# A change to a kernel

A Trainium2 kernel in raw Bass. Each change is traced through the code before it is run; then its result is given, and at the end why.

## The inputs

From the reference program:

~~~python
D_MODEL = 2048
BATCH = 1
SEQ = 256
DEPTH = 1
N_MIXERS = 3
PLE_DIM = 256
NORM_EPS = 1e-6
NEG_INF = -1e30
TINY = 1e-30
Q_BLOCK = 128
N_BUCKETS = 32
BUCKET_MAX_DIST = 2048
N_BIAS_HEADS = 16
LRU_WIDTH = D_MODEL
LRU_BLOCKS = 8
LRU_BLOCK_W = LRU_WIDTH // LRU_BLOCKS
CONV_W = 4
LRU_C = 8.0
DIL_PATTERNS = ((128, 1), (512, 4), (2048, 16))
N_DIL = len(DIL_PATTERNS)
DIL_HEADS = 16
DIL_HEAD_DIM = 64
DIL_WIDTH = DIL_HEADS * DIL_HEAD_DIM
DIL_IN_COLS = N_DIL * 3 * DIL_WIDTH + DIL_WIDTH
NSA_HEADS = 16
NSA_KV_GROUPS = 4
NSA_REP = NSA_HEADS // NSA_KV_GROUPS
NSA_HEAD_DIM = 128
NSA_WIDTH = NSA_HEADS * NSA_HEAD_DIM
NSA_KV_WIDTH = NSA_KV_GROUPS * NSA_HEAD_DIM
CMP_BLOCK = 32
CMP_STRIDE = 16
CMP_HIDDEN = 512
SEL_BLOCK = 64
SEL_TOPK = 16
WIN = 512
SEL_QCHUNK = 16
FORCE_BONUS = 1e4
NSA_SPLITS = (NSA_WIDTH,) + (NSA_KV_WIDTH,) * 6 + (3 * NSA_HEADS, NSA_WIDTH)
NSA_IN_COLS = sum(NSA_SPLITS)
CTX_LEN = 256
GRID_W = 64
D_CONV = D_MODEL // 2
CONV_WIDTH = 31
def setup_inputs(seed=0):
    out = dict(first_inputs(seed))
    for name, value in second_inputs(seed + 1).items():
        if name != "x":
            out[name + "_2"] = value
    return out
def setup_inputs(seed=0):
    import zlib
    import numpy as np
    out = dict(_drawn_inputs(seed))
    spreads = {}
    factors = {'a_b_r': 23.717,
     'a_b_i': 8.0,
     'ctx_2': 8.0,
     'c_ctx_2': 8.0,
     'b_mod_2': 2.765,
     'norm_pre_mix_2': 4.624,
     'norm_post_mix_2': 6.061,
     'norm_pre_mlp_2': 5.13,
     'norm_post_mlp_2': 6.042,
     'conv_dw_b_2': 42.97,
     'conv_ln_g_2': 52.377,
     'conv_ln_b_2': 200.0,
     'hgrn_lb_logits_2': 8.0,
     'hgrn_norm_g_2': 7.763}
    for name, (base, spread) in spreads.items():
        noise = np.random.default_rng([zlib.crc32(name.encode()), seed]).standard_normal(out[name].shape)
        drawn = base * np.exp(spread * noise) if base else spread * noise
        out[name] = jnp.asarray(drawn.astype(out[name].dtype))
    for name, factor in factors.items():
        out[name] = (out[name] * factor).astype(out[name].dtype)
    return out
~~~

## The kernel

This version passes the check below. Parts that the changes do not touch are left out, as marked.

~~~python
from contextlib import ExitStack
import numpy as np
import concourse.bass as bass
from concourse import mybir
F32 = mybir.dt.float32
BF16 = mybir.dt.bfloat16
U8 = mybir.dt.uint8
ALU = mybir.AluOpType
ACT = mybir.ActivationFunctionType
AX_X = mybir.AxisListType.X
P = 128
T = 256
D = 2048
KT = D // P
NF = 4
NB = 4
LA = 3
GBANKS = 4
KB = 256
PARAMS = [
    ("norm_pre", 16), ("norm_post", 16), ("conv_w", 64), ("conv_b", 16), ("b_r", 16), ("b_i", 16),
    ("lam", 16), ("c", 16), ("cc", 16), ("b_mod", 96), ("npm", 16), ("nqm", 16), ("npl", 16),
    ("nql", 16), ("dw_w", 31 * 8), ("dw_b", 8), ("ln_g", 8), ("ln_b", 8), ("lb", 32), ("hng", 8),
]
PCOL = {}
_at = 0
for _n, _w in PARAMS:
    PCOL[_n] = _at
    _at += _w
NPARAM = _at
NCONST = 128 + 4
WEIGHTS = [
    ("a_in", 32), ("a_gates", 4), ("a_out", 16), ("ple_g", 16), ("ple_p", 2), ("mod", 96), ("w_in", 88),
    ("pw", 8), ("hout", 8), ("w_out", 16), ("mlp1", 64), ("mlp2", 64),
]
class Line:
    def __init__(self, sem):
        self.sem, self.n, self.queue, self.seen = sem, 0, [], {}
    def needs(self, waits):
        out = []
        for w in waits:
            if w is not None and self.seen.get(w[0], 0) < w[1]:
                self.seen[w[0]] = w[1]
                out.append(w)
        return out
    def op(self, fn, *waits, inc=True):
        self.queue.append((self.needs(waits), fn, self.sem if inc else None, 1))
        if inc:
            self.n += 1
        return (self.sem, self.n)
    def dma(self, fn, sem, count, *waits):
        self.queue.append((self.needs(waits), fn, sem, 16))
        return (sem, 16 * count)
    def last(self):
        return (self.sem, self.n)
def program(nc, ins, out):
    with ExitStack() as ctx:
        build(nc, ctx, ins, out)
def build(nc, ctx, ins, out):
    def sb(name, shape, dt):
        return ctx.enter_context(nc.sbuf_tensor(name, shape, dt))
    sems = {}
    def sem(name):
        sems[name] = ctx.enter_context(nc.semaphore(name))
        return name
    WF = sb("WF", [P, NF, 2048], F32)
    WH = sb("WH", [P, NB, 2048], BF16)
    WL = sb("WL", [P, NB, 2048], BF16)
    PR = sb("PR", [P, NPARAM], F32)
    CN = sb("CN", [P, NCONST], F32)
    MK = sb("MK", [P, 7, P], U8)
    ONES = sb("ONES", [P, 3, P], F32)
    MOD = sb("MOD", [P, 96], F32)
    MODC = sb("MODC", [P, 32], F32)
    MS = sb("MS", [P, 4], F32)
    SM = sb("SM", [P, 512], F32)
    V4 = sb("V4", [P, KT, 4], BF16)
    AR = sb("AR", [P, 134 * KB], F32)
    bank = [ctx.enter_context(nc.psum_tensor(f"bank{i}", [P, 512], F32)) for i in range(8)]
    DR = nc.dram_tensor("x_kept", (P, KT * T), F32, kind="Internal").ap()
    pe, act, dve, pool, sp = (Line(sem(n)) for n in ("s_pe", "s_act", "s_dve", "s_pool", "s_sp"))
    ring = [sem(f"s_w{i}") for i in range(NF)]
    s_par, s_x, s_c, s_p, s_keep, s_back, s_out = (
        sem(n) for n in ("s_par", "s_x", "s_c", "s_p", "s_keep", "s_back", "s_out"))
    def area(at, tiles, t=T):
        a = AR[:, int(at * KB):int(at * KB) + tiles * t]
        return a.rearrange("p (k t) -> p k t", t=t)
    def split_area(at, tiles):
        a = AR[:, int(at * KB):int(at * KB) + tiles * T].bitcast(BF16)
        return a.rearrange("p (k h t) -> p k h t", h=2, t=T)
    def par(name, i=0, n=1):
        return PR[:, PCOL[name] + i:PCOL[name] + i + n]
    tiny = [0]
    def small(n):
        tiny[0] += n
        assert tiny[0] <= 512
        return SM[:, tiny[0] - n:tiny[0]]
    ident = CN[:, 0:128]
    eps = CN[:, 128:129]
    zero_c = CN[:, 129:130]
    bank_free = [[] for _ in range(8)]
    blocks = []
    def issue(i):
        b = blocks[i]
        w = b["size"]
        src = ins[b["name"]][b["index"]]
        b["landed"] = sp.dma(lambda e, i=i, w=w, src=src: e.dma_start(WF[:, i % NF, 0:w], src),
                             ring[i % NF], i // NF + 1,
                             blocks[i - NF]["split"] if i >= NF else None)
    def split(i):
        b = blocks[i]
        w = b["size"]
        used = blocks[i - NB]["used"] if i >= NB else None
        hi = act.op(lambda e, i=i, w=w: e.activation(WH[:, i % NB, 0:w], WF[:, i % NF, 0:w], ACT.Copy),
                    b["landed"], used)
        b["split"] = dve.op(lambda e, i=i, w=w: e.tensor_tensor(WL[:, i % NB, 0:w], WF[:, i % NF, 0:w],
                                                                 WH[:, i % NB, 0:w], ALU.subtract),
                            hi, used)
    state = {"issued": 0, "split": 0, "at": 0, "bank": 0}
    def advance(upto):
        while state["split"] < min(upto + 1, len(blocks)):
            while state["issued"] < min(state["split"] + NF, len(blocks)):
                issue(state["issued"])
                state["issued"] += 1
            split(state["split"])
            state["split"] += 1
    background = []
    def step(n=1):
        for _ in range(n):
            while background:
                try:
                    next(background[0])
                    break
                except StopIteration:
                    background.pop(0)
    def finish():
        while background:
            step()
    def next_bank():
        g = state["bank"] % GBANKS
        state["bank"] += 1
        return g
    def product(g, tiles, cols, moving, ready, first=True, last=True, used=None, pace=0):
        i = state["at"]
        n = len(tiles)
        N = cols
        tok = None
        for j, (off, kt) in enumerate(tiles):
            w = [blocks[i]["split"], ready[kt] if ready is not None else None]
            if j == 0 and first:
                w += bank_free[g]
            wh = WH[:, i % NB, off:off + P]
            wl = WL[:, i % NB, off:off + P]
            parts = moving(kt)
            for m, (wt, mv, no) in enumerate(((wh, parts[0], N), (wh, parts[1], N), (wl, parts[0], N))):
                if mv is None:
                    continue
                st = first and j == 0 and m == 0
                sp_ = last and j == n - 1 and m == 2
                end = j == n - 1 and m == 2
                o = bank[g][:, 0:mv.free_size()]
                tok = pe.op(lambda e, o=o, wt=wt, mv=mv, st=st, sp_=sp_: e.matmul(
                    o, wt, mv, start=st, stop=sp_, skip_group_check=True), *w, inc=end)
                w = []
            if pace and (j + 1) % pace == 0 and j + 1 < n:
                step()
        if last:
            bank_free[g] = []
        return tok
    def begin():
        advance(state["at"] + LA)
        return blocks[state["at"]]
    def end(tok):
        blocks[state["at"]]["used"] = tok
        state["at"] += 1
    def halves(S):
        return lambda kt: (S[:, kt, 0, :], S[:, kt, 1, :])
    def linear(S, ready, evac, tiles_per_block, kts, pace=8):
        begin()
        toks = []
        for n in range(tiles_per_block):
            g = next_bank()
            tiles = [(kt * P * tiles_per_block + n * P, kt) for kt in range(kts)]
            tok = product(g, tiles, T, halves(S), ready, pace=pace)
            toks.append((g, tok, n))
        end(toks[-1][1])
        for g, tok, n in toks:
            bank_free[g] = evac(n, bank[g][:, 0:T], tok)
        step()
    def mod_block(nt):
        begin()
        g = next_bank()
        tiles = [(kt * P, kt) for kt in range(KT)]
        mv = lambda kt: (V4[:, kt, :], None)
        i = state["at"]
        tok = None
        for j, (off, kt) in enumerate(tiles):
            w = [blocks[i]["split"], v4_ready] + (bank_free[g] if j == 0 else [])
            wh = WH[:, i % NB, off:off + P]
            wl = WL[:, i % NB, off:off + P]
            pe.op(lambda e, g=g, wh=wh, kt=kt, j=j: e.matmul(
                bank[g][:, 0:4], wh, V4[:, kt, :], start=(j == 0), stop=False, skip_group_check=True),
                *w, inc=False)
            tok = pe.op(lambda e, g=g, wl=wl, kt=kt, j=j: e.matmul(
                bank[g][:, 0:2], wl, V4[:, kt, 0:2], start=False, stop=(j == KT - 1), skip_group_check=True),
                inc=(j == KT - 1))
        end(tok)
        a = act.op(lambda e, g=g: e.activation(MS[:, 0:4], bank[g][:, 0:4], ACT.Copy), tok, dve.last())
        bank_free[g] = [a]
        t = dve.op(lambda e, nt=nt: e.scalar_tensor_tensor(
            MOD[:, nt:nt + 1], MS[:, 0:1], MS[:, 2:3], par("b_mod", nt), ALU.add, ALU.add), a, par_in)
        if nt < 32:
            t = dve.op(lambda e, nt=nt: e.scalar_tensor_tensor(
                MODC[:, nt:nt + 1], MS[:, 1:2], MS[:, 3:4], par("b_mod", nt), ALU.add, ALU.add))
        mod_tok[nt] = t
    mod_tok = {}
    def plan(name, index, size=2048):
        blocks.append({"name": name, "index": index, "size": size})
    order = []
    mods = {"early": list(range(32)), "late": list(range(32, 80)), "end": list(range(80, 96))}
    def add(kind, name, i, size=2048):
        order.append((kind, i))
        plan(name, i, size)
    def add_mod(pile, n=1):
        for _ in range(n):
            if mods[pile]:
                add("mod", "mod", mods[pile].pop(0))
    for j in range(8):
        for n in range(2):
            add("xb", "a_in", 2 * j + n)
        if j >= 1:
            add_mod("early")
        if j % 2 == 0 and j >= 2:
            add("gates", "a_gates", j // 2 - 1)
    for j in range(16):
        add("gate", "a_in", 16 + j)
        if j == 1:
            add("gates", "a_gates", 3)
        if j % 2 and j > 1:
            add_mod("early")
    for j in range(16):
        add("aout", "a_out", j)
        add_mod("early")
    while mods["early"]:
        add_mod("early")
    for j in range(2):
        add("plep", "ple_p", j)
    for j in range(16):
        add("pleg", "ple_g", j)
    for part, nts in (("i", range(0, 8)), ("ff", range(8, 16)), ("fb", range(16, 24))):
        for t in nts:
# ... lines 252 to 269 left out
    for j in range(64):
        add("mlp2", "mlp2", j)
    par_in = None
    sp.dma(lambda e: e.dma_start(PR[:, :], ins["params"]), s_par, 1)
    sp.dma(lambda e: e.dma_start(CN[:, :], ins["consts"]), s_par, 2)
    MF = AR[:, 104 * KB:104 * KB + 7 * P].rearrange("p (l t) -> p l t", t=P)
    par_in = sp.dma(lambda e: e.dma_start(MF, ins["masks"]), s_par, 3)
    dve.op(lambda e: e.tensor_copy(MK[:, :, :], MF), par_in)
    XT = area(0, 16)
    x_in = sp.dma(lambda e: e.dma_start(XT, ins["xT"].rearrange("p (k t) -> p k t", t=T)), s_x, 1)
    PT = area(110, 2)
    p_in = sp.dma(lambda e: e.dma_start(PT, ins["pT"].rearrange("p (k t) -> p k t", t=T)), s_p, 1)
    CT = area(112, 16)
    c_in = []
    def load_ctx():
        c_in.append(sp.dma(lambda e: e.dma_start(CT, ins["ctxT"].rearrange("p (k t) -> p k t", t=T)), s_c, 1))
    for i, v in enumerate((1.0 / D, 1.0 / 1024, 1.0 / 128)):
        ones_ok = pool.op(lambda e, i=i, v=v: e.memset(ONES[:, i, :], v))
    TMP = 128
    SQ = [area(TMP, 1)[:, 0, :], area(TMP + 1, 1)[:, 0, :]]
    ACC = area(TMP + 2, 1)[:, 0, :]
    RSTD = [area(TMP + 3, 1)[:, 0, :], area(TMP + 4, 1)[:, 0, :]]
    E0 = area(TMP + 5, 1)[:, 0, :]
    def inv_rms(g, cols, dst, tok, free=()):
        a = act.op(lambda e: e.activation(dst, bank[g][:, 0:cols], ACT.Sqrt, bias=eps), tok, par_in, *free)
        bank_free[g] = [a]
        return dve.op(lambda e: e.reciprocal(dst, dst), a)
    def mean_of(g, which, src, tok, cols=T):
        return pe.op(lambda e: e.matmul(bank[g][:, 0:cols], ONES[:, which, :], src, start=True, stop=True,
                                        skip_group_check=True), tok, ones_ok, *bank_free[g])
    UX = split_area(16, 16)
    UC = split_area(32, 16)
    BIG = area(48, 16)
    def whole_square(src, src_tok, dst_rstd):
        a = act.op(lambda e: e.activation(BIG, src, ACT.Square), src_tok, dve.last())
        r = dve.op(lambda e: e.tensor_reduce(ACC, BIG.rearrange("p k t -> p t k"), AX_X, ALU.add),
                   a, pe.last())
        m = mean_of(7, 0, ACC, r)
        return inv_rms(7, T, dst_rstd, m)
    advance(-1)
    while state["issued"] < NF:
        issue(state["issued"])
        state["issued"] += 1
    load_ctx()
    ux_ready = []
    for k in range(KT):
        a = act.op(lambda e, k=k: e.activation(UX[:, k, 0, :], XT[:, k, :], ACT.Copy, scale=par("norm_pre", k)),
                   x_in, par_in)
        ux_ready.append(dve.op(lambda e, k=k: e.scalar_tensor_tensor(
            UX[:, k, 1, :], XT[:, k, :], par("norm_pre", k), UX[:, k, 0, :], ALU.mult, ALU.subtract),
            a, x_in, par_in))
    RX = RSTD[0]
# ... lines 322 to 326 left out
    for v in range(2):
        a = act.op(lambda e, v=v: e.activation(V4[:, :, v], cf[:, 16 * v:16 * v + 16], ACT.Copy), d)
        v4_ready = dve.op(lambda e, v=v: e.tensor_tensor(V4[:, :, 2 + v], cf[:, 16 * v:16 * v + 16], V4[:, :, v],
                                                         ALU.subtract), a)
    lam = par("lam", 0, 16)
    nl, al, el, sl, s2, ql, nsp, psp = (small(16) for _ in range(8))
    def chain(fn, *w):
        return dve.op(fn, dve.last(), *w)
    chain(lambda e: e.tensor_scalar(nl, lam, -1.0, None, ALU.mult), par_in)
    t = chain(lambda e: e.tensor_tensor(al, nl, lam, ALU.max))
    t = act.op(lambda e: e.activation(el, al, ACT.Exp, scale=-1.0), t)
    chain(lambda e: e.tensor_scalar(sl, el, 2.0, None, ALU.add), t)
    chain(lambda e: e.reciprocal(sl, sl))
    chain(lambda e: e.tensor_tensor(sl, sl, el, ALU.mult))
    chain(lambda e: e.tensor_tensor(s2, sl, sl, ALU.mult))
    chain(lambda e: e.tensor_scalar(ql, s2, 1.0 / 17, None, ALU.mult))
    for k in range(7, 0, -1):
        chain(lambda e, k=k: e.scalar_tensor_tensor(ql, ql, 1.0 / (2 * k + 1), s2, ALU.add, ALU.mult))
    chain(lambda e: e.scalar_tensor_tensor(ql, ql, 1.0, sl, ALU.add, ALU.mult))
    chain(lambda e: e.tensor_scalar(nl, nl, 0.0, None, ALU.max))
    chain(lambda e: e.scalar_tensor_tensor(ql, ql, 2.0, nl, ALU.mult, ALU.add))
    chain(lambda e: e.tensor_scalar(nsp, ql, -8.0, None, ALU.mult))
    sp_tok = chain(lambda e: e.tensor_scalar(psp, ql, 8.0, None, ALU.mult))
    lb, oml, lm, le = small(16), small(16), small(16), small(32)
    l4 = PR[:, PCOL["lb"]:PCOL["lb"] + 32].rearrange("p (d n k) -> p d n k", d=2, n=2)
# ... lines 352 to 354 left out
    chain(lambda e: e.tensor_tensor(lm3, l4[:, :, 0, :], l4[:, :, 1, :], ALU.max), par_in)
    chain(lambda e: e.tensor_tensor(le4[:, :, 0, :], l4[:, :, 0, :], lm3, ALU.subtract))
    t = chain(lambda e: e.tensor_tensor(le4[:, :, 1, :], l4[:, :, 1, :], lm3, ALU.subtract))
    t = act.op(lambda e: e.activation(le, le, ACT.Exp), t)
    chain(lambda e: e.tensor_tensor(lb3, le4[:, :, 0, :], le4[:, :, 1, :], ALU.add), t)
# ... lines 360 to 365 left out
    H = area(64, 16)
    XB = area(80, 2)
    GT = area(82, 4)
    YS = split_area(88, 16)
# ... lines 370 to 372 left out
    def conv4(ft, ps, tok):
# ... lines 374 to 383 left out
        xc_ready[ft] = dve.op(lambda e: e.tensor_tensor(XCs[:, ft % 8, 1, :], xc, XCs[:, ft % 8, 0, :],
                                                        ALU.subtract), h)
        return [a]
    def recurrence(g):
        fts = [4 * g + k for k in range(4)]
        for k, ft in enumerate(fts):
            act.op(lambda e, k=k, ft=ft: e.activation(AA[:, k, :], RR[:, k, :], ACT.Exp, scale=nsp[:, ft:ft + 1]),
                   act.last(), sp_tok, rec_done.get(g - 1))
        for k, ft in enumerate(fts):
            a = act.op(lambda e, k=k, ft=ft: e.activation(RR[:, k, :], RR[:, k, :], ACT.Tanh,
                                                          scale=psp[:, ft:ft + 1]))
# ... lines 395 to 402 left out
        yield
        for k, ft in enumerate(fts):
            d2 = dve.op(lambda e, k=k, ft=ft: e.tensor_tensor_scan(H[:, ft, :], AA[:, k, :], II[:, k, :], 0.0,
                                                                   ALU.mult, ALU.add), d)
# ... lines 407 to 409 left out
    def gates(g):
        begin()
        toks = []
        for b in range(2):
            for ri in range(2):
                for n in range(2):
                    gk = next_bank()
                    tiles = [(((b * 2 + ri) * 2 + k) * T + n * P, k) for k in range(2)]
                    f0 = 4 * g + 2 * b
                    mv = lambda k, f0=f0: (XCs[:, (f0 + k) % 8, 0, :], XCs[:, (f0 + k) % 8, 1, :])
                    tok = product(gk, tiles, T, mv, {k: xc_ready[f0 + k] for k in range(2)})
                    ft = f0 + n
                    dst = (RR if ri == 0 else II)[:, ft % 4, :]
                    bias = par("b_r" if ri == 0 else "b_i", ft)
                    a = act.op(lambda e, dst=dst, gk=gk, bias=bias: e.activation(
                        dst, bank[gk][:, 0:T], ACT.Sigmoid, bias=bias), tok, rec_done.get(g - 1))
# ... lines 426 to 430 left out
    def gate_evac(ft, ps, tok):
        z, s = GT[:, ft % 2, :], GT[:, 2 + ft % 2, :]
        prev = ys_ready.get(ft - 2)
        d = dve.op(lambda e: e.tensor_tensor(z, ps, RX, ALU.mult), tok, prev)
        a = act.op(lambda e: e.activation(s, z, ACT.Sigmoid), d, prev)
        d2 = dve.op(lambda e: e.tensor_tensor(z, z, s, ALU.mult), a)
        d2 = dve.op(lambda e: e.tensor_tensor(z, z, H[:, ft, :], ALU.mult), d2, h_tok[ft])
        a = act.op(lambda e: e.activation(YS[:, ft, 0, :], z, ACT.Copy), d2)
        ys_ready[ft] = dve.op(lambda e: e.tensor_tensor(YS[:, ft, 1, :], z, YS[:, ft, 0, :], ALU.subtract), a)
        return [d]
    sq_tok = {}
    def square_in(ft, src, tok, last=15):
# ... lines 443 to 455 left out
    def scaled_out(YO, scale, scale_tok, fresh):
        def evac(ft, ps, tok):
            y = YO[:, ft, :]
            act.op(lambda e: e.activation(y, ps, ACT.Copy, scale=scale(ft)), tok, scale_tok(ft), *fresh)
            return [square_in(ft, ps, tok)]
        return evac
    def stat(dst):
        m = mean_of(7, 0, ACC, sq_tok["acc"])
        return inv_rms(7, T, dst, m, [dve.last()])
    def add_normed(X, YO, rs, rs_tok, k, w=1, *waits):
        d = dve.op(lambda e: e.tensor_tensor(YO[:, k:k + w, :], YO[:, k:k + w, :], rs_b(rs, w), ALU.mult),
                   rs_tok, act.last(), *waits)
        return dve.op(lambda e: e.tensor_tensor(X[:, k:k + w, :], X[:, k:k + w, :], YO[:, k:k + w, :], ALU.add), d)
    def rs_b(rs, w):
        return bass.AP(tensor=rs.tensor, offset=rs.offset, ap=[rs.ap[0], [0, w], [1, T]])
    def modulated(S, X, gsc, sh, rs, rs_tok, m_tok, ready, fresh, k, tmp):
        t = tmp[:, k % 2, :]
        d = dve.op(lambda e: e.scalar_tensor_tensor(t, X[:, k, :], gsc[:, k:k + 1], rs, ALU.mult, ALU.mult),
                   rs_tok, m_tok, *fresh)
        a = act.op(lambda e: e.activation(S[:, k, 0, :], t, ACT.Identity, bias=sh(k)), d, *fresh)
        ready.append(dve.op(lambda e: e.scalar_tensor_tensor(S[:, k, 1, :], t, sh(k), S[:, k, 0, :], ALU.add,
                                                             ALU.subtract), a))
    aout_tok = {}
    YO = area(48, 16)
    aout_evac = None
    DS = split_area(88, 16)
    PP = area(64, 16)
    PS = split_area(44, 2)
# ... lines 484 to 493 left out
    TM = area(106, 2)
    RC = RSTD[1]
# ... lines 496 to 498 left out
    CV, CO = area(0, 8), area(8, 8)
    CS = split_area(48, 8)
    SGH = area(32, 16)
    Y1 = area(0, 16)
    OH = split_area(56, 8)
# ... lines 504 to 506 left out
    UM = split_area(48, 16)
    MID = split_area(64, 64)
# ... lines 509 to 525 left out
    BIGC = area(16, 16)
    def blocks_of(X, m):
        return X.rearrange("p (n two m) -> p n two m", two=2, m=m)
    def totals(Tt):
        return Tt.rearrange("p (n two) -> p n two", two=2)
    def spread(Tt, which, m):
        v = totals(Tt)[:, :, which]
        return bass.AP(tensor=v.tensor, offset=v.offset, ap=[v.ap[0], v.ap[1], [0, m]])
    def flat(X):
        return X.rearrange("p k t -> p (k t)")
    def ctx_states():
# ... lines 537 to 560 left out
        TK = [AR[:, 64 * KB:67 * KB], AR[:, 72 * KB:75 * KB]]
        s_tok = {}
        for h in range(8):
            for st in range(2):
                c = slice(h * T + st * P, h * T + st * P + P)
                for x, (src, bk) in enumerate(((flat(Vc), 4), (KF, 4), (KBk, 5))):
                    o = bank[bk][:, (x % 2) * 256 + st * P:(x % 2) * 256 + st * P + P]
                    tt = pe.op(lambda e, o=o, s=src[:, c]: e.transpose(o, s, ident), kdone, par_in,
                               *bank_free[4], *bank_free[5])
# ... lines 570 to 575 left out
            for x in range(2):
                for st in range(2):
                    o = bank[6][:, x * P:x * P + P]
                    l = tk[:, 256 + 256 * x + st * P:256 + 256 * x + st * P + P]
                    r = tk[:, st * P:st * P + P]
                    s_tok[h] = pe.op(lambda e, o=o, l=l, r=r, st=st: e.matmul(
                        o, l, r, start=(st == 0), stop=(st == 1), skip_group_check=True), a2, *bank_free[6])
            a = act.op(lambda e, h=h: e.activation(S0[:, h, :, :], bank[6][:, 0:256].rearrange(
                "p (d v) -> p d v", d=2), ACT.Copy), s_tok[h], kdone)
# ... lines 585 to 587 left out
    def alternating(X, quad0, m, head):
        start = X.offset + head * T + quad0 * P
        ap = [[2 * m, 64 // m], [512 + m, 2]]
        if m > 1:
            ap.append([1, m])
        return bass.AP(tensor=X.tensor, offset=start, ap=[X.ap[0]] + ap)
    def hgrn_pair(pr):
        h0 = 2 * pr
        KK = AR[:, 56 * KB:60 * KB]
        QQ = AR[:, 60 * KB:64 * KB]
        KD = AR[:, 64 * KB:66 * KB]
        S = AR[:, 66 * KB:70 * KB]
        TT = AR[:, 70 * KB:76 * KB]
        XK = [AR[:, 76 * KB:78 * KB], AR[:, 78 * KB:80 * KB]]
# ... lines 602 to 613 left out
        for h in range(2):
            for st in range(2):
                o = bank[6][:, (2 * h + st) * P:(2 * h + st + 1) * P]
                t = pe.op(lambda e, o=o, s=v[:, h * T + st * P:h * T + st * P + P]: e.transpose(o, s, ident),
                          *start, *bank_free[6], par_in)
        vt = act.op(lambda e: e.activation(v, bank[6][:, :], ACT.Copy), t)
        bank_free[6] = [vt]
        yield
        S4 = S.rearrange("p (quad x) -> p quad x", quad=4)
        sd = bass.AP(tensor=S.tensor, offset=S.offset, ap=[S.ap[0], [3 * 256, 2], [1, 256]])
        for qd in range(2):
            for h in range(2):
                o = bank[4][:, (2 * qd + h) * P:(2 * qd + h + 1) * P]
                c = slice(h * T + qd * P, h * T + qd * P + P)
                t = pe.op(lambda e, o=o, l=KD[:, c], r=q[:, c]: e.matmul(o, l, r, start=True, stop=True,
                                                                         skip_group_check=True),
                          d, *bank_free[4])
        sdiag = act.op(lambda e: e.activation(sd, bank[4][:, :].rearrange("p (a x) -> p a x", a=2), ACT.Copy),
# ... lines 632 to 634 left out
        tf, tb = f, b
        at = 0
        m = 1
        level = 0
# ... lines 639 to 641 left out
        while m < P:
# ... lines 643 to 647 left out
            for qd in range(2):
                for h in range(2):
                    o = bank[bk][:, (2 * qd + h) * P:(2 * qd + h + 1) * P]
                    l = xk[:, h * T + qd * P:h * T + qd * P + P]
                    r = alternating(QQ, qd, m, h)
                    t = pe.op(lambda e, o=o, l=l, r=r: e.matmul(o, l, r, start=True, stop=True,
                                                                skip_group_check=True),
                              d, c, *bank_free[bk])
            xk_used = t
            mk = MK[:, level, :]
            mkb = bass.AP(tensor=mk.tensor, offset=mk.offset, ap=[mk.ap[0], [0, 4], [1, P]])
            nf, nb = TT[:, at:at + 256 // m], TT[:, at + 256 // m:at + 512 // m]
            at += 512 // m
            dve.op(lambda e, nf=nf, x=totals(tf): e.tensor_tensor(nf, x[:, :, 0], x[:, :, 1], ALU.mult), d)
            dt = dve.op(lambda e, nb=nb, x=totals(tb): e.tensor_tensor(nb, x[:, :, 0], x[:, :, 1], ALU.mult))
# ... lines 663 to 670 left out
            d = dve.op(lambda e, x=x, s=spread(tb, 0, m): e.tensor_tensor(x, x, s, ALU.mult), dt)
            sdv = bass.AP(tensor=S.tensor, offset=S.offset, ap=[S.ap[0], [3 * 256, 2], [P, 2], [1, P]])
            spred = dve.op(lambda e, bk=bk, mkb=mkb: e.copy_predicated(
                sdv, mkb.rearrange("p (a b) x -> p a b x", a=2), bank[bk][:, :].rearrange(
# ... lines 675 to 680 left out
        for h in range(2):
            lo, hi = slice(h * T, h * T + P), slice(h * T + P, h * T + T)
            o = bank[4][:, h * P:h * P + P]
            pe.op(lambda e, o=o, l=kf[:, lo], r=qf[:, hi]: e.matmul(o, l, r, start=True, stop=True,
                                                                    skip_group_check=True), d, *bank_free[4])
            o = bank[4][:, 256 + h * P:256 + h * P + P]
            t = pe.op(lambda e, o=o, l=kb[:, hi], r=qb[:, lo]: e.matmul(o, l, r, start=True, stop=True,
                                                                        skip_group_check=True))
        so = act.op(lambda e: e.activation(S4[:, 1:3, :], bank[4][:, :].rearrange("p (a x) -> p a x", a=2),
                                           ACT.Copy), t)
# ... lines 691 to 696 left out
        for h in range(2):
            o = bank[6][:, h * T:h * T + T]
            for st in range(2):
                r = bass.AP(tensor=S.tensor, offset=S.offset + st * 512 + h * P, ap=[S.ap[0], [256, 2], [1, P]])
                pe.op(lambda e, o=o, l=v[:, h * T + st * P:h * T + st * P + P], r=r, st=st: e.matmul(
                    o, l, r, start=(st == 0), stop=False, skip_group_check=True),
                    so, spred, vt, *bank_free[6])
            pe.op(lambda e, o=o, l=S0[:, h0 + h, 0, :], r=qf[:, h * T:h * T + T]: e.matmul(
                o, l, r, start=False, stop=False, skip_group_check=True), d)
            t = pe.op(lambda e, o=o, l=S0[:, h0 + h, 1, :], r=qb[:, h * T:h * T + T]: e.matmul(
                o, l, r, start=False, stop=True, skip_group_check=True), d)
            yield
        ov = q
# ... lines 710 to 722 left out
    def readout_split():
        ready = {}
        for h in range(8):
            a = act.op(lambda e, h=h: e.activation(OH[:, h, 0, :], Qx[:, h, :], ACT.Copy), fwd["o", 3], pe.last())
            ready[h] = dve.op(lambda e, h=h: e.tensor_tensor(OH[:, h, 1, :], Qx[:, h, :], OH[:, h, 0, :],
                                                             ALU.subtract), a)
            yield
        fwd["oh"] = ready
    def conv_branch():
# ... lines 732 to 734 left out
        for t in range(8):
            u, o = CV[:, t, :], CO[:, t, :]
            d = dve.op(lambda e, t=t, u=u, o=o: e.tensor_scalar(o, u, wcol(15, t), par("dw_b", t), ALU.mult, ALU.add),
                       last)
            offs = [x for x in range(-15, 16) if x] if t < 4 else [x for x in range(-3, 4) if x]
            for n, x in enumerate(offs):
                if t < 4:
                    u3, o3 = (z.rearrange("p (r w) -> p r w", w=64) for z in (u, o))
                    src = u3[:, :, max(x, 0):64 + min(x, 0)]
                    dst = o3[:, :, max(-x, 0):64 + min(-x, 0)]
                else:
                    src = u[:, 64 * max(x, 0):T + 64 * min(x, 0)]
                    dst = o[:, 64 * max(-x, 0):T + 64 * min(-x, 0)]
                d = dve.op(lambda e, src=src, dst=dst, x=x, t=t: e.scalar_tensor_tensor(
                    dst, src, wcol(15 + x, t), dst, ALU.mult, ALU.add), d)
                if n % 5 == 4:
                    yield
            yield
        ACC2, MU = SQ[0], SQ[1]
        r = dve.op(lambda e: e.tensor_reduce(ACC2, CO.rearrange("p k t -> p t k"), AX_X, ALU.add), d, act.last(),
                   pool.last())
        m = mean_of(7, 1, ACC2, r)
        a = act.op(lambda e: e.activation(MU, bank[7][:, 0:T], ACT.Copy), m, pool.last(), dve.last())
        bank_free[7] = [a]
        yield
        d = dve.op(lambda e: e.tensor_tensor(CO, CO, rs_b(MU, 8), ALU.subtract), a)
        a = act.op(lambda e: e.activation(CV, CO, ACT.Square), d)
        r = dve.op(lambda e: e.tensor_reduce(ACC2, CV.rearrange("p k t -> p t k"), AX_X, ALU.add), a)
        m = mean_of(7, 1, ACC2, r)
        rt = inv_rms(7, T, MU, m)
        yield
        d = dve.op(lambda e: e.tensor_tensor(CO, CO, rs_b(MU, 8), ALU.mult), rt)
        for t in range(8):
            d = dve.op(lambda e, t=t: e.tensor_scalar(CO[:, t, :], CO[:, t, :], par("ln_g", t), par("ln_b", t),
                                                      ALU.mult, ALU.add), d)
        a = act.op(lambda e: e.activation(CV, CO, ACT.Sigmoid), d)
        yield
        d = dve.op(lambda e: e.tensor_tensor(CO, CO, CV, ALU.mult), a)
        ready = {}
        for t in range(8):
            a = act.op(lambda e, t=t: e.activation(CS[:, t, 0, :], CO[:, t, :], ACT.Copy), d, pe.last())
            ready[t] = dve.op(lambda e, t=t: e.tensor_tensor(CS[:, t, 1, :], CO[:, t, :], CS[:, t, 0, :],
                                                             ALU.subtract), a)
            if t % 4 == 3:
                yield
        fwd["cs"] = ready
    def linear_both(evac):
        begin()
        g = next_bank()
        i = state["at"]
        tok = None
        for kt in range(KT):
            w = [blocks[i]["split"], um_ready[kt], uc_ready[kt]] + (bank_free[g] if kt == 0 else [])
            wh, wl = WH[:, i % NB, kt * P:kt * P + P], WL[:, i % NB, kt * P:kt * P + P]
            xs = [UX[:, kt, hl, :] for hl in range(2)]
            both = [bass.AP(tensor=x.tensor, offset=x.offset, ap=[x.ap[0], [8192, 2], [1, T]]) for x in xs]
            for m, (wt, mv) in enumerate(((wh, both[0]), (wh, both[1]), (wl, both[0]))):
                tok = pe.op(lambda e, g=g, wt=wt, mv=mv, kt=kt, m=m: e.matmul(
                    bank[g][:, :], wt, mv, start=(kt == 0 and m == 0), stop=(kt == KT - 1 and m == 2),
                    skip_group_check=True), *w, inc=(kt == KT - 1 and m == 2))
                w = []
            if kt in (3, 7, 11):
                step()
        end(tok)
        bank_free[g] = evac(bank[g][:, 0:T], bank[g][:, T:2 * T], tok)
        step()
    def evac_v(t):
        def evac(px, pc, tok):
            toks["v"][t] = act.op(lambda e: e.activation(Vx[:, t, :], px, ACT.Copy), tok, *phase)
            toks["vc"][t] = act.op(lambda e: e.activation(Vc[:, t, :], pc, ACT.Copy), tok, *phase)
            return [toks["vc"][t]]
        return evac
    def evac_f(t, X, C, kx, kc, dcol):
        def evac(px, pc, tok):
            for dst, src, k in ((X[:, t, :], px, kx), (C[:, t, :], pc, kc)):
                a = act.op(lambda e, dst=dst, src=src: e.activation(dst, src, ACT.Sigmoid), tok, *phase)
                toks[k][t] = dve.op(lambda e, dst=dst: e.tensor_scalar(
                    dst, dst, oml[:, dcol + t:dcol + t + 1], lb[:, dcol + t:dcol + t + 1], ALU.mult, ALU.add),
                    a, lb_tok)
            return [a]
        return evac
    e0 = {"tok": None, "n": 0}
    ETMP = [area(TMP + 5, 1)[:, 0, :], RSTD[1]]
    def gated(dst, scale, key, t):
        def evac(n, ps, tok):
            s = dst
            a = act.op(lambda e: e.activation(s, ps, ACT.Sigmoid), tok, *phase)
            toks[key][t] = dve.op(lambda e: e.scalar_tensor_tensor(s, ps, scale, s, ALU.mult, ALU.mult), a)
            return [toks[key][t]]
        return evac
    def times_sigmoid(dst, key, t, before):
        def evac(n, ps, tok):
            i = e0["n"] % 2
            e0["n"] += 1
            s = ETMP[i]
            a = act.op(lambda e: e.activation(s, ps, ACT.Sigmoid), tok, e0.get(i))
            e0[i] = toks[key][t] = dve.op(lambda e: e.tensor_tensor(dst, dst, s, ALU.mult), a, before(t))
            return [a]
        return evac
    phase = []
    cursor = 0
    i = 0
    while i < len(order):
        kind, j = order[i]
        i += 1
        first = [k for k, _ in order[:i]].count(kind) == 1
        if kind == "mod":
            mod_block(j)
# ... lines 843 to 850 left out
        elif kind == "aout":
            if first:
                finish()
                phase = [pe.last(), dve.last()]
                ao = scaled_out(YO, lambda ft: par("norm_post", ft), lambda ft: None, phase)
            linear(YS, ys_ready, lambda n, ps, tok, j=j: ao(j, ps, tok), 1, KT)
        elif kind == "plep":
            if first:
                finish()
                r1 = stat(RSTD[0])
                for k in range(2):
                    a = act.op(lambda e, k=k: e.activation(PS[:, k, 0, :], PT[:, k, :], ACT.Copy), p_in, pe.last())
                    plep_ready.append(dve.op(lambda e, k=k: e.tensor_tensor(
                        PS[:, k, 1, :], PT[:, k, :], PS[:, k, 0, :], ALU.subtract), a, p_in))
                after_c = [pe.last(), dve.last()]
                for k in range(0, KT, 2):
# ... lines 867 to 869 left out
                    ds_ready[k] = ds_ready[k + 1] = dve.op(lambda e, k=k: e.tensor_tensor(
                        DS[:, k:k + 2, 1, :], XT[:, k:k + 2, :], DS[:, k:k + 2, 0, :], ALU.subtract), a)
            begin()
            for n in range(8):
# ... lines 874 to 880 left out
        elif kind == "pleg":
            if first:
                background.append(prepare_ctx())
            def pleg_evac(n, ps, tok, j=j):
                s = GT2[j % 2]
                a = act.op(lambda e: e.activation(s, ps, ACT.Sigmoid), tok, x2_tok.get(j - 2))
                d = dve.op(lambda e: e.tensor_tensor(s, s, PP[:, j, :], ALU.mult), a, pp_tok[j])
                x2_tok[j] = dve.op(lambda e: e.tensor_tensor(XT[:, j, :], XT[:, j, :], s, ALU.add), d)
                square_in(j, XT[:, j, :], x2_tok[j])
                return [a]
            GT2 = [area(108, 1)[:, 0, :], area(109, 1)[:, 0, :]]
            if first and "rc" not in fwd:
                while "rc" not in fwd:
                    step()
            linear(DS, ds_ready, pleg_evac, 1, KT)
        elif kind == "i":
            if first:
                finish()
                r3 = stat(RSTD[0])
# ... lines 900 to 923 left out
            def cv_evac(n, ps, tok, t=j - 40):
                toks["cv"][t] = act.op(lambda e: e.activation(CV[:, t, :], ps, ACT.Copy), tok, kept, *phase)
                return [toks["cv"][t]]
# ... lines 927 to 932 left out
        elif kind == "gh":
            if first:
                dead = [dve.last(), pe.last()]
            def gh_evac(n, ps, tok, t=j - 72):
                toks["gh"][t] = act.op(lambda e: e.activation(SGH[:, t, :], ps, ACT.Sigmoid), tok, *dead)
                return [toks["gh"][t]]
            linear(UX, um_ready, gh_evac, 1, KT, pace=4)
        elif kind == "pw":
            if first:
                while "cs" not in fwd:
                    step()
                dead = [dve.last(), pe.last()]
            def pw_evac(n, ps, tok, j=j):
                t = 2 * j + n
                toks["y1"][t] = act.op(lambda e: e.activation(Y1[:, t, :], ps, ACT.Copy), tok, *dead)
                return [toks["y1"][t]]
# ... lines 949 to 952 left out
        elif kind == "hout":
            if first:
                finish()
                background.append(readout_split())
# ... lines 957 to 959 left out
            def hout_evac(n, ps, tok, j=j):
                t = 2 * j + n
                y = SGH[:, t, :]
                d0 = dve.op(lambda e: e.tensor_tensor(y, ps, y, ALU.mult), tok, toks["gh"][t])
                d = dve.op(lambda e: e.tensor_tensor(y, y, Y1[:, t, :], ALU.add), d0, toks["y1"][t])
                a = act.op(lambda e: e.activation(YS2[:, t, 0, :], y, ACT.Copy), d, *dead)
                ys2_ready[t] = dve.op(lambda e: e.tensor_tensor(YS2[:, t, 1, :], y, YS2[:, t, 0, :], ALU.subtract), a)
                return [d0]
            linear(OH, fwd["oh"], hout_evac, 2, 8)
        elif kind == "wout":
            if first:
                back = sp.dma(lambda e: e.dma_start(XT2, DR.rearrange("p (k t) -> p k t", t=T)), s_back, 1,
                              kept, dve.last(), act.last())
# ... lines 973 to 975 left out
        elif kind == "mlp1":
            if first:
# ... lines 978 to 991 left out
                MT = area(0, 4)
            def mlp1_evac(n, ps, tok, j=j):
                r, q = MT[:, j % 2, :], MT[:, 2 + j % 2, :]
                a0 = act.op(lambda e: e.activation(r, ps, ACT.Relu), tok, mid_ready.get(j - 2), *dead)
                d = dve.op(lambda e: e.tensor_tensor(q, r, r, ALU.mult), a0)
                a = act.op(lambda e: e.activation(MID[:, j, 0, :], q, ACT.Copy), d)
                mid_ready[j] = dve.op(lambda e: e.tensor_tensor(MID[:, j, 1, :], q, MID[:, j, 0, :], ALU.subtract), a)
                return [a0]
            linear(UM, u2_ready, mlp1_evac, 1, KT)
        elif kind == "mlp2":
            if first:
                d = dve.op(lambda e: e.tensor_tensor(ggf, MOD[:, 80:96], par("nql", 0, 16), ALU.mult), dve.last())
                m2 = scaled_out(YO2, lambda ft: ggf[:, ft:ft + 1], lambda ft, d=d: d, [pe.last(), dve.last()])
            begin()
            q4 = j % 4
            if q4 == 0:
                g = next_bank()
            ready = [mid_ready[16 * q4 + kt] for kt in range(KT)]
            tok = product(g, [(kt * P, kt) for kt in range(KT)], T,
                          lambda kt, q4=q4: (MID[:, 16 * q4 + kt, 0, :], MID[:, 16 * q4 + kt, 1, :]), ready,
                          first=q4 == 0, last=q4 == 3)
            end(tok)
            if q4 == 3:
                bank_free[g] = m2(j // 4, bank[g][:, 0:T], tok)
    r6 = stat(RSTD[0])
    ov = out.rearrange("p (k t) -> p k t", t=T)
    done = None
    for k in range(0, KT, 2):
        d = add_normed(XT2, YO2, RSTD[0], r6, k, 2)
        done = sp.dma(lambda e, k=k: e.dma_start(ov[:, k:k + 2, :], XT2[:, k:k + 2, :]), s_out, k // 2 + 1, d)
    sp.queue.append(([done, kept], None, None, 0))
    blk = ctx.enter_context(nc.Block())
    def run(line):
        def body(eng):
            for waits, fn, s, by in line.queue:
                for name, value in waits:
                    eng.wait_ge(sems[name], value)
                if fn is None:
                    continue
                x = fn(eng)
                if s is not None:
                    x.then_inc(sems[s], by)
        return body
# ... lines 1035 to 1039 left out
def masks():
    s = np.arange(P)[:, None]
    t = np.arange(P)[None, :]
    return np.stack([((s // (2 << l) == t // (2 << l)) & (s // (1 << l) != t // (1 << l))).astype(np.float32)
                     for l in range(7)], axis=1)
def kernel(**inputs):
# ... lines 1046 to 1048 left out
    def feat(x):
        return x.reshape(-1, P).T
    def tokens(x):
        return np.ascontiguousarray(x.T.reshape(-1, P, T).transpose(1, 0, 2).reshape(P, -1))
    def tiles(w, cols):
        k, n = w.shape
        return np.ascontiguousarray(
            w.reshape(k // P, P, n // cols, cols).transpose(2, 1, 0, 3).reshape(n // cols, P, -1))
# ... lines 1057 to 1089 left out
    for n, v in arrays.items():
        args[n] = nc.dram_tensor(f"in_{n}", v.shape, mybir.dt.from_np(v.dtype), kind="ExternalInput").ap()
    out = nc.dram_tensor("out_0", (P, KT * T), F32, kind="ExternalOutput").ap()
# ... lines 1093 to 1097 left out
~~~

## The check

Each version is built for the chip and then run in the instruction-level simulator with its race detector on. The run must end, and the outputs must be finite and agree with the reference within bounds. A version can fail by a data race, a semaphore race, a deadlock, NaN or inf, wrong values, a read of memory that it has not written, or a refusal by the build. The simulator fills memory that was never written with NaN and refuses most reads of bytes that still belong to an earlier tile.

## Change 1, to the kernel above

~~~diff
--- before.py
+++ after.py
@@ -12,7 +12,7 @@
 T = 256
 D = 2048
 KT = D // P
-NF = 4
+NF = 2
 NB = 4
 LA = 3
 GBANKS = 4
@@ -44,6 +44,8 @@
                 out.append(w)
         return out
     def op(self, fn, *waits, inc=True):
+        if self.sem == "s_dve":
+            waits = list(waits) + [(self.sem, self.n)]
         self.queue.append((self.needs(waits), fn, self.sem if inc else None, 1))
         if inc:
             self.n += 1
@@ -64,8 +66,9 @@
         sems[name] = ctx.enter_context(nc.semaphore(name))
         return name
     WF = sb("WF", [P, NF, 2048], F32)
-    WH = sb("WH", [P, NB, 2048], BF16)
-    WL = sb("WL", [P, NB, 2048], BF16)
+    WH = sb("WH", [P, 4, 2048], F32)
+    WL = sb("WL", [P, 512], F32)
+    DUM = WL
     PR = sb("PR", [P, NPARAM], F32)
     CN = sb("CN", [P, NCONST], F32)
     MK = sb("MK", [P, 7, P], U8)
@@ -74,7 +77,7 @@
     MODC = sb("MODC", [P, 32], F32)
     MS = sb("MS", [P, 4], F32)
     SM = sb("SM", [P, 512], F32)
-    V4 = sb("V4", [P, KT, 4], BF16)
+    V4 = sb("V4", [P, KT, 4], F32)
     AR = sb("AR", [P, 134 * KB], F32)
     bank = [ctx.enter_context(nc.psum_tensor(f"bank{i}", [P, 512], F32)) for i in range(8)]
     DR = nc.dram_tensor("x_kept", (P, KT * T), F32, kind="Internal").ap()
@@ -85,7 +88,18 @@
     def area(at, tiles, t=T):
         a = AR[:, int(at * KB):int(at * KB) + tiles * t]
         return a.rearrange("p (k t) -> p k t", t=t)
+    class Pair:
+        def __init__(self, at, tiles):
+            self.a = area(at, tiles)
+        def __getitem__(self, ix):
+            _, k, h, t = ix
+            if h == 0:
+                return self.a[:, k, t]
+            n = (k.stop - k.start) if isinstance(k, slice) else 1
+            d = DUM[:, 0:n * T].rearrange("p (k t) -> p k t", t=T)
+            return d if isinstance(k, slice) else d[:, 0, :]
     def split_area(at, tiles):
+        return Pair(at, tiles)
         a = AR[:, int(at * KB):int(at * KB) + tiles * T].bitcast(BF16)
         return a.rearrange("p (k h t) -> p k h t", h=2, t=T)
     def par(name, i=0, n=1):
@@ -113,9 +127,7 @@
         used = blocks[i - NB]["used"] if i >= NB else None
         hi = act.op(lambda e, i=i, w=w: e.activation(WH[:, i % NB, 0:w], WF[:, i % NF, 0:w], ACT.Copy),
                     b["landed"], used)
-        b["split"] = dve.op(lambda e, i=i, w=w: e.tensor_tensor(WL[:, i % NB, 0:w], WF[:, i % NF, 0:w],
-                                                                 WH[:, i % NB, 0:w], ALU.subtract),
-                            hi, used)
+        b["split"] = hi
     state = {"issued": 0, "split": 0, "at": 0, "bank": 0}
     def advance(upto):
         while state["split"] < min(upto + 1, len(blocks)):
@@ -150,12 +162,12 @@
             if j == 0 and first:
                 w += bank_free[g]
             wh = WH[:, i % NB, off:off + P]
-            wl = WL[:, i % NB, off:off + P]
+            wl = wh
             parts = moving(kt)
-            for m, (wt, mv, no) in enumerate(((wh, parts[0], N), (wh, parts[1], N), (wl, parts[0], N))):
+            for m, (wt, mv, no) in ((2, (wh, parts[0], N)),):
                 if mv is None:
                     continue
-                st = first and j == 0 and m == 0
+                st = first and j == 0
                 sp_ = last and j == n - 1 and m == 2
                 end = j == n - 1 and m == 2
                 o = bank[g][:, 0:mv.free_size()]
@@ -197,13 +209,10 @@
         for j, (off, kt) in enumerate(tiles):
             w = [blocks[i]["split"], v4_ready] + (bank_free[g] if j == 0 else [])
             wh = WH[:, i % NB, off:off + P]
-            wl = WL[:, i % NB, off:off + P]
-            pe.op(lambda e, g=g, wh=wh, kt=kt, j=j: e.matmul(
-                bank[g][:, 0:4], wh, V4[:, kt, :], start=(j == 0), stop=False, skip_group_check=True),
-                *w, inc=False)
-            tok = pe.op(lambda e, g=g, wl=wl, kt=kt, j=j: e.matmul(
-                bank[g][:, 0:2], wl, V4[:, kt, 0:2], start=False, stop=(j == KT - 1), skip_group_check=True),
-                inc=(j == KT - 1))
+            wl = wh
+            tok = pe.op(lambda e, g=g, wh=wh, kt=kt, j=j: e.matmul(
+                bank[g][:, 0:4], wh, V4[:, kt, :], start=(j == 0), stop=j == KT - 1, skip_group_check=True),
+                *w, inc=j == KT - 1)
         end(tok)
         a = act.op(lambda e, g=g: e.activation(MS[:, 0:4], bank[g][:, 0:4], ACT.Copy), tok, dve.last())
         bank_free[g] = [a]
@@ -785,12 +794,12 @@
         tok = None
         for kt in range(KT):
             w = [blocks[i]["split"], um_ready[kt], uc_ready[kt]] + (bank_free[g] if kt == 0 else [])
-            wh, wl = WH[:, i % NB, kt * P:kt * P + P], WL[:, i % NB, kt * P:kt * P + P]
+            wh, wl = WH[:, i % NB, kt * P:kt * P + P], None
             xs = [UX[:, kt, hl, :] for hl in range(2)]
-            both = [bass.AP(tensor=x.tensor, offset=x.offset, ap=[x.ap[0], [8192, 2], [1, T]]) for x in xs]
-            for m, (wt, mv) in enumerate(((wh, both[0]), (wh, both[1]), (wl, both[0]))):
+            both = [bass.AP(tensor=x.tensor, offset=x.offset, ap=[x.ap[0], [4096, 2], [1, T]]) for x in xs]
+            for m, (wt, mv) in ((2, (wh, both[0])),):
                 tok = pe.op(lambda e, g=g, wt=wt, mv=mv, kt=kt, m=m: e.matmul(
-                    bank[g][:, :], wt, mv, start=(kt == 0 and m == 0), stop=(kt == KT - 1 and m == 2),
+                    bank[g][:, :], wt, mv, start=(kt == 0), stop=(kt == KT - 1 and m == 2),
                     skip_group_check=True), *w, inc=(kt == KT - 1 and m == 2))
                 w = []
             if kt in (3, 7, 11):
~~~

### Trace

1. The hunks, in order.
- `NF = 4` becomes 2: the WF slots, the `ring` semaphores, and the waits of `issue`.
- `Line.op`: every DVE op also waits `(s_dve, n)`.
- WH becomes F32 [P,4,2048]. WL shrinks to F32 [P,512] and is named DUM.
- V4 becomes F32.
- `split_area` returns `Pair`: h=0 is an F32 tile of AR, h=1 is a view of DUM.
- `split`: the DVE subtract is gone, and `b["split"] = hi`, an `s_act` token.
- `product`: one matmul per tile, m=2, `st = first and j == 0`.
- `mod_block`: one matmul of four columns per kt.
- `linear_both`: one matmul per kt, with step 4096 in place of 8192.

2. NF=2, first trips. `advance(-1)` does nothing, then `issue(0)` and `issue(1)` use ring 0 and ring 1, count 1. The first `begin` calls `advance(3)`. With split=0 the inner loop needs issued < 2, so nothing is issued and split(0) is recorded. With split=1, `issue(2)` goes to slot 0, ring 0, count 2, and waits `blocks[0]["split"]`, which exists. A middle trip i=101 uses slot 1, count 51, and waits split(99). In general i < split+2 gives i-2 < split, so the token is always present. Each recorded wait points to something recorded earlier, so no cycle forms in the printed lines.

3. Can two DMAs fill one ring semaphore together? DMA i+2 on ring i%2 waits for the ACT copy of block i, and that copy waited for `landed` of i, the full 16·(i//2+1). The Trainium skill's DMA page warns about two DMAs in flight sharing a semaphore; here they are never both in flight. The WF slot has one reader left, the ACT copy, and that reader is the token waited on.

4. The WH slot. `hi` waits `used` of block i-4. At `advance(at+3)` the newest split is at+3, and i-4 = at-1 has its `used` set by `end`. PE waits `blocks[i]["split"]`, the ACT write itself. WL no longer feeds any matmul, since `wl = wh` or None.

5. The DVE self wait. At n=0, `seen.get(...,0) < 0` is false, so no wait is queued. At n=k the wait is for k increments by earlier DVE ops, all queued before. It cannot block, and it orders the repeated writes into DUM. Older DVE tokens in the same list are either filtered or weaker.

6. Space. WF+WH+WL was 32768+16384+16384 = 65536 bytes per partition and is now 16384+32768+2048 = 51200. V4 goes from 128 to 256 bytes. The total falls.

7. Pair addressing. `UX[:, k, 0, :]` gives `a[:, k, t]`, [P,256] F32, the bytes that both bf16 halves of tile k had. `DS[:, k:k+2, 1, :]` gives n=2, exactly 512 elements of DUM. An int k gives `d[:, 0, :]`, [P,256], matching the input shapes. Every printed use has four indices. Uses inside conv4, prepare_ctx and other left-out lines cannot be seen.

8. Does anything read DUM or write it from another engine? The printed h=1 outputs are all `dve.op`. `product` builds `parts[1]` but uses only `parts[0]`. `linear_both` builds `both[1]` from DUM and never issues it. So no unwritten bytes are read. `pool.last()` shows Pool work in unseen lines, whose operands are not shown.

9. `linear_both`: UX starts at 16·256 and UC at 32·256, a distance of 4096 F32 elements. Step 4096 reaches UC tile kt. For kt=15 the second run starts at (32+15)·256 and ends at 48·256, inside AR. The output is 512 fp32, one bank; the Trainium skill's TensorE page allows 512 moving columns for all dtypes. Both operands are F32, as in `mean_of`.

10. Accumulation. `product`: j=0 has start true when `first`, later ones false, and the increment is on j=n-1 with m=2. For mlp2, q4=0 starts, q4=1..3 continue on the same g with no `next_bank` between, and q4=3 stops. `mod_block`: start at j=0, stop and increment at j=15.

11. Values. `V4[:, :, 2+v]` is cf − V4[:, :, v] = 0 in F32. MS[0]+MS[2] then equals the full product, likewise MS[1]+MS[3]. With full F32 halves, dropping the hi·lo and lo·hi products loses nothing: `activation(..., Copy)` of F32 to F32 keeps the value, and the weights are unrounded.

12. Readiness of moving operands. `ready` tokens are still DVE ops. Each waits the ACT write and reads it as its subtrahend, so the token still implies the F32 tile is complete, for example `ux_ready` and `mid_ready[j]`.

13. What ordering left with the removed DVE op? PE once waited on `s_dve` at each block, DVE on `s_act`, and ACT through `landed` on older DVE work. The accesses are taken one by one.
- `times_sigmoid` writes RSTD[1] with `e0.get(1)` None at first, while RC is the same area read by DVE in the context stage. Its `tok` follows PE work that waited `um_ready`, DVE tokens made after `finish()` at "i". The self-wait chain puts every earlier DVE op before them, so the write is ordered.
- `stat`: `inv_rms` waits `dve.last()`, and its reciprocal waits ACT, which waited the matmul reading ACC.
- `gates` and `recurrence` write RR, II and AA with `rec_done.get(g - 1)`.
- `pleg_evac` waits `x2_tok.get(j - 2)`, `mlp1_evac` waits `mid_ready.get(j - 2)`, `mod_block` waits `dve.last()` before MS.
- `add_normed` waits `act.last()`. `hout_evac` waits the gh and y1 tokens.

14. The ACT write now covers the upper half of each tile, formerly a later DVE write. Could a DVE reader of old bytes still run? In `modulated`, `mlp1_evac`, `gate_evac` and `hout_evac`, the ACT copy waits the DVE op just before it, which stands behind all earlier ones. `CS` waits d and `pe.last()`. `PS` waits `pe.last()` and follows the ACT op of `stat` that waited `dve.last()`; ACT is strict FIFO by the Trainium skill's TensorE page. For `OH`, `fwd["o", 3]` and `pe.last()` are waited, though the line that sets the former is left out.

15. PSUM. Banks 0–3 are freed by evac tokens: `gate_evac` returns the DVE reader d, `evac_f` the second of two in-order ACT readers, and `gated` the DVE op after its ACT reader. None of them leaned on the WL subtract. Banks 4–7 keep `bank_free` lists; their refills in hgrn_pair and ctx_states are partly left out.

16. Weighing. No printed line yields a fault: tokens exist, space shrinks, strides match and values stay exact. The riskiest new access is the shared DUM write together with the full-width ACT write into Pair tiles. The first is closed by `waits = list(waits) + [(self.sem, self.n)]`, the second by the ACT waits on fresh DVE tokens. What remains is an unseen line that leaned on the removed DVE waits or uses a Pair some other way. The forecast is a pass.

Verdict before the run: it passes the check (chance of passing: 82 in 100).

### Result

The version passed the check.

## Why change 1 passed

A near version failed with a data race:

~~~text
RaceCondition: Single-core race (core 0)
WRITE(WL) without proper synchronization with prior op WRITE(WL) which is DVE instruction #2, but this WRITE is only synchronized with DVE instructions through #0.
Prior Instruction I-11193 : DVE TensorScalarPtr wait:S[s_x]>=16 out=[dt.float32@WL_set:[[512, 128], [1, 256]]] in=[dt.float32@AR_set:[[34304, 128], [1, 256]], dt.float32@PR_set:[[664, 128], [1, 1]], dt.float32@AR_set+4096:[[34304, 128], [1, 256]]] op0=AluOpType.mult reverse0=False op1=AluOpType.subtract reverse1=False apply_transpose=False is_tensor_scalar_addr=False is_scalar_tensor_tensor=True is_tensor_tensor_scan=False negate_second_output=False  update:S[s_dve]++1
[cut]
~~~

From that version to this one:

~~~diff
--- before.py
+++ after.py
@@ -45,4 +45,6 @@
         return out
     def op(self, fn, *waits, inc=True):
+        if self.sem == "s_dve":
+            waits = list(waits) + [(self.sem, self.n)]
         self.queue.append((self.needs(waits), fn, self.sem if inc else None, 1))
         if inc:
~~~

`Pair.__getitem__` sends every h=1 tile to the same bytes, `DUM[:, 0:n * T]`. All residue writes into `Pair` tiles, such as the `scalar_tensor_tensor` into `UX[:, k, 1, :]`, therefore overwrite one another. In the kernel before the change, each went to its own bytes of AR.

The near version's message shows this. The prior op is the DVE write of 256 floats into `WL_set`, with AR offset 0 and `AR_set+4096` as inputs, which are tile 0 of XT and UX. Its only printed wait is `S[s_x]>=16`. A later write to WL was synchronised with DVE only through #0, not #2. The later op is not named; likely it is the k=1 pass of the same loop, whose waits are an ACT token, `x_in` and `par_in`, none of them DVE.

The version that passed adds `waits = list(waits) + [(self.sem, self.n)]` for `s_dve`, so each DVE op waits for all earlier ones. The message gives the deciding rule: two DVE writes to the same bytes need proper synchronization, here a wait.

Dropping the residue matmuls loses nothing, because the h=0 tiles, WH and V4 are now F32. The other new access, `linear_both` with step 4096, lands on UC, since the areas start at 16·256 and 32·256.

The trace in hindsight. The forecast was right. Step 5 decided it, naming the DVE self wait as what orders the repeated writes into DUM. Recounted and correct: 65536 against 51200 bytes, 128 against 256 for V4, ring count 51 at block 101, and the UX to UC distance of 4096.

Step 13 rests partly on left-out lines: the `linear` call behind `times_sigmoid` and the making of `um_ready` are not printed. Step 14's `fwd["o", 3]` and step 15's upper banks are also partly unseen. The pass settles these doubts for the simulator's check only; nothing was run on a chip.

To carry over. When separate DVE output tiles are redirected to one scratch buffer that nobody reads, check that every pair of writes to it is ordered by a wait or an explicit drain, even though all are on a single engine.
